# A change to a kernel

A Trainium2 kernel in raw Bass. Each change is traced through the code before it is run; then its result is given, and at the end why.

## The inputs

From the reference program:

~~~python
D_MODEL = 1024
BATCH = 1
SEQ = 256
DEPTH = 2
N_BRANCH = 4
HEAD_DIM = 64
BRANCH_WIDTH = D_MODEL // N_BRANCH
N_HEADS = BRANCH_WIDTH // HEAD_DIM
NORM_EPS = 1e-6
RW_DECAY_LORA = 64
RW_AAA_LORA = 64
RW_GATE_LORA = 128
RW_DECAY_SCALE = 0.606531
RW_LN_EPS = 64e-5
SB_BLOCK = 128
RET_CHUNK = 128
RET_GN_EPS = 1e-5
ROPE_BASE = 10000.0
CONV_WIDTH = 31
CONV_LN_EPS = 1e-5
D_FF = 2816
N_EXPERTS = 8
TOP_K = 2
D_FF_EXPERT = 1408
MOE_BLOCK = 256
RW_IN = 3 * BRANCH_WIDTH + RW_DECAY_LORA + RW_AAA_LORA + RW_GATE_LORA
SB_IN = 3 * BRANCH_WIDTH
RET_IN = 4 * BRANCH_WIDTH
CONV_IN = 2 * BRANCH_WIDTH
N_IN = RW_IN + SB_IN + RET_IN + CONV_IN
MIX_SPLITS = [RW_IN, RW_IN + SB_IN, RW_IN + SB_IN + RET_IN]
RW_SPLITS = [BRANCH_WIDTH, 2 * BRANCH_WIDTH, 3 * BRANCH_WIDTH,
             3 * BRANCH_WIDTH + RW_DECAY_LORA, 3 * BRANCH_WIDTH + RW_DECAY_LORA + RW_AAA_LORA]
N_A_LAYERS = DEPTH // 2
N_B_LAYERS = DEPTH - N_A_LAYERS
LRU_WIDTH = D_MODEL
LRU_HEADS = 8
def setup_inputs(seed=0):
    out = dict(first_inputs(seed))
    for name, value in second_inputs(seed + 1).items():
        if name != "x":
            out[name + "_2"] = value
    return out
def setup_inputs(seed=0):
    import zlib
    import numpy as np
    out = dict(_drawn_inputs(seed))
    spreads = {}
    factors = {'rw_k_k': 3.069,
     'rw_ln_b': 8.0,
     'conv_b': 4.878,
     'conv_ln_b': 8.0,
     'a_norm_2': 5.052,
     'a_gate_b_2': 8.0,
     'kv_norm_2': 8.0,
     'k_norm_2': 8.0,
     'cmp_pos_2': 28.139,
     'cmp_b1_2': 51.428,
     'cmp_b2_2': 37.368,
     'b_norm_2': 8.0,
     'b_gate_b_2': 64.0,
     'q_norm_2': 8.0,
     'f_norm_2': 3.169}
    for name, (base, spread) in spreads.items():
        noise = np.random.default_rng([zlib.crc32(name.encode()), seed]).standard_normal(out[name].shape)
        drawn = base * np.exp(spread * noise) if base else spread * noise
        out[name] = __import__('jax').numpy.asarray(drawn.astype(out[name].dtype))
    for name, factor in factors.items():
        out[name] = (out[name] * factor).astype(out[name].dtype)
    return out
~~~

## The kernel

This version passes the check below. Parts that the changes do not touch are left out, as marked.

~~~python
from contextlib import ExitStack
import numpy as np
import concourse.bass as bass
from concourse import mybir
F32 = mybir.dt.float32
F32R = mybir.dt.float32r
I32 = mybir.dt.int32
U32 = mybir.dt.uint32
ALU = mybir.AluOpType
ACT = mybir.ActivationFunctionType
AX = mybir.AxisListType.X
P = 128
T = 256
TT = T // P
D = 1024
KT = D // P
HD = 64
NH = 4
NHQ = 16
G = 4
# ... lines 21 to 25 left out
LN_EPS = 1e-5
TAPS = 31
TAPS2 = 4
# ... lines 29 to 35 stand in the diff
HID = 256
NEG = -1e30
LEVELS = 7
# ... lines 39 to 43 left out
SLAB = 4096
RING = 3
IN_SLABS, OUT_SLABS = 6, 3
EXPERT_SLABS = IN_SLABS + OUT_SLABS
HALF_SLAB = SLAB // 2
OUT_UNIT = 2 * IN_SLABS
OUT_UNITS = 2 * OUT_SLABS
UNITS = [*range(FT), *range(OUT_UNIT, OUT_UNIT + OUT_UNITS)]
SPLIT_BUFS = 3
# ... lines 53 to 57 left out
    place, at = {}, 0
# ... lines 59 to 81 left out
        at, n = CONSTS[name]
# ... lines 83 to 130 left out
def parameter_array(a):
    c = np.zeros((P, N_PARAMS), np.float32)
    def put(name, v, rows=slice(0, P)):
        at, n = PARAMS[name]
# ... lines 135 to 161 left out
    w2 = a["cmp_w2_2"].reshape(2, 2, P, HD)
# ... lines 163 to 171 left out
def weight_stream(a):
    slabs = []
    def add(w):
        w = w.reshape(P, -1)
        slab = np.zeros((P, SLAB), np.float32)
        slab[:, :w.shape[1]] = w
        slabs.append(slab)
    def rows(w):
        return w.reshape(-1, P, w.shape[-1]).transpose(1, 0, 2)
    def wide(w):
        for n in range(0, w.shape[1], 512):
            cut = w[:, n:n + 512]
            if cut.shape[1] < 512:
                cut = np.concatenate([cut, np.zeros((cut.shape[0], 512 - cut.shape[1]), np.float32)], 1)
            add(rows(cut))
    def expert(w1, w3, w2):
        for f in range(0, FE, 2 * P):
            pad = np.zeros((D, max(0, f + 2 * P - FE)), np.float32)
            cut = rows(np.concatenate([w1[:, f:f + 2 * P], pad, w3[:, f:f + 2 * P], pad], 1))
# ... lines 191 to 196 stand in the diff
        order = [w[:, 0:rw], w[:, rw:rw + 512], w[:, sb:sb + 512],
                 w[:, rw + 512:sb], w[:, sb + 512:sb + 768], w[:, sb + 768:ret], w[:, ret:]]
        wide(np.concatenate(order, 1))
        for i in range(4):
            wide(a["w_gate"][l, i])
        for i in range(0, 4, 2):
            add(rows(np.concatenate([a["w_branch"][l, b] for b in BRANCH_ORDER[i:i + 2]])))
        wide(a["w_out"][l])
        if l == 0:
            for h in range(2):
                s = slice(h * FE, h * FE + FE)
# ... lines 208 to 214 stand in the diff
            w = a["f_w_in_2"][l]
            expert(w[:, :2 * FE][:, s], w[:, 2 * FE:][:, s], a["f_w_out_2"][l][s])
    wide(a["a_w_in_2"][0])
    add(a["a_gate_w_2"][0].transpose(2, 0, 1, 3))
# ... lines 219 to 231 left out
        self.sem, self.names, self.count = sem, names, 0
    def at(self, name, rnd=0):
        return rnd * len(self.names) + self.names.index(name) + 1
    def mark(self, ins, name, rnd=0):
# ... lines 236 to 241 left out
        self.eng, self.sem, self.count = eng, sem, 0
# ... lines 243 to 245 left out
    def run(self, ins, steps=None, name=None, rnd=0):
        if steps is None:
            self.count += 1
            ins.then_inc(self.sem, 1)
            self.eng.wait_ge(self.sem, self.count)
        else:
            self.eng.wait_ge(steps.sem, steps.mark(ins, name, rnd))
def build(nc, stream, consts_in, params_in, x_in, out):
    n_slabs = stream.shape[0]
    assert EXPERT_SLABS % RING == 0
    with ExitStack() as ctx:
        def sb(name, shape, dt=F32):
            return ctx.enter_context(nc.sbuf_tensor(name, shape, dt))
        def sem(name):
            return ctx.enter_context(nc.semaphore(name))
# ... lines 261 to 263 left out
        ring = sb("ring", [P, RING, SLAB])
        consts = sb("consts", [P, N_CONSTS])
        params = sb("params", [P, N_PARAMS])
        small = sb("small", [P, 256])
        router_gates = sb("router_gates", [P, TT, NE])
        crowded = sb("crowded", [P, 1], I32)
        top_index = sb("top_index", [P, TT, 8], U32)
        glu = sb("glu", [P, 2, T])
        with ExitStack() as shared:
            def split_operand(name, shape, dt=F32R):
                return shared.enter_context(nc.sbuf_tensor(name, shape, dt))
            w_hi = split_operand("w_hi", [P, SPLIT_BUFS, HALF_SLAB])
            w_lo = split_operand("w_lo", [P, SPLIT_BUFS, HALF_SLAB])
# ... lines 277 to 282 stand in the diff
            at, n = CONSTS[name]
            return consts[:, at:at + n]
        def par(name, i=0, n=1, rows=slice(0, P)):
            at, _ = PARAMS[name]
            return params[rows, at + i:at + i + n]
        def w(at, *dims, rows=slice(0, P)):
            n = 1
            for d in dims:
                n *= d
            ap = work[rows, at:at + n]
            return ap if len(dims) == 1 else ap.rearrange(
                "p (a b) -> p a b" if len(dims) == 2 else "p (a b c) -> p a b c", **dict(zip("abc", dims)))
        def bank(b, n=1, rows=slice(0, P)):
            return banks[rows, b:b + n, :].rearrange("p a b -> p (a b)")
        def grid(ap, a):
            return ap.rearrange("p (a b) -> p a b", a=a)
# ... lines 299 to 305 left out
        PT, VT, BR, SIG, MATS, INV, MX = 0, 5632, 6656, 8704, 16896, 20992, 25088
# ... lines 307 to 310 left out
        MERGED = SIG + 512 * 4 * BRANCH_ORDER[0]
        pT = w(PT, 22, T)
# ... lines 313 to 324 stand in the diff
        loaded = sem("loaded")
        landed = [sem(f"landed{i}") for i in range(RING)]
        slab_used = sem("slab_used")
# ... lines 328 to 353 left out
        glu_full, glu_silu, glu_done = sem("glu_full"), sem("glu_silu"), sem("glu_done")
        ffn_added = sem("ffn_added")
        input_half, input_hi, input_lo = sem("input_half"), sem("input_hi"), sem("input_lo")
        unit_hi, unit_lo = sem("unit_hi"), sem("unit_lo")
        hidden_hi, hidden_lo = sem("hidden_hi"), sem("hidden_lo")
# ... lines 359 to 367 stand in the diff
        lru_conv = sem("lru_conv")
        LR_V = Steps(sem("lru_vector"), "rate", "square0", "done0", "square1", "done1")
# ... lines 370 to 385 left out
        FIRST_EXPERT = {"dense": 0, "moe": 2, "f0": 2 + NE, "f1": 4 + NE}
        MIX, REC, ATT = 7 + 8 + 2 + 2, 4 + 1 + 2, 3 + 2 + 2 + 2
# ... lines 388 to 393 stand in the diff
        TASKS = [(g, a, b) for g in range(G) for a in range(TT) for b in range(2)]
        def at_s(k):
# ... lines 396 to 403 left out
        def wait_unit_free(eng, name, h, u):
            before, part = u - SPLIT_BUFS, 2 * SPLIT[name] + h
            if before >= OUT_UNIT:
                eng.wait_ge(out_used, part * OUT_UNITS + before - OUT_UNIT + 1)
            elif before >= 0:
                eng.wait_ge(glu_full, (FIRST_EXPERT[name] + h) * FT + min(before, FT - 1) + 1)
            elif part:
                eng.wait_ge(out_used, part * OUT_UNITS + before + 1)
# ... lines 412 to 417 left out
        def _(sp):
# ... lines 419 to 421 left out
            def load_slab(slot, n, cols=SLAB):
                sp.dma_start(ring[:, slot % RING, 0:cols], stream[n, :, 0:cols]).then_inc(landed[slot % RING], 16)
            def singles(first, last):
                for n in range(first, last):
                    if n >= RING:
                        sp.wait_ge(slab_used, n + 1 - RING)
                    load_slab(n, n)
            def parts(first, count):
                with sp.Fori(0, count) as e:
                    for j in range(EXPERT_SLABS):
                        sp.wait_ge(slab_used, e * EXPERT_SLABS + (first + j + 1 - RING))
# ... lines 433 to 443 left out
            sp.wait_ge(ffn_added, 4 * (FIRST_EXPERT["f1"] + 2) + 1)
# ... lines 445 to 447 left out
        def _(pool):
            def ffn_split(name):
                for h in range(2):
                    for t in range(FT):
                        pool.wait_ge(glu_done, (h + FIRST_EXPERT[name]) * FT + t + 2)
                        n = (h + 2 * SPLIT[name]) * FT + t + 1
                        pool.tensor_copy(g_hi[:, t, :], hidden[:, t, :]).then_inc(hidden_hi, 1)
# ... lines 455 to 460 stand in the diff
                RW_G.mark(pool.memset(w(MATS, 4096), 0.0), "zeroed", l)
                pool.wait_ge(RW_V.sem, RW_V.at("mats1", l))
                for n in range(LEVELS):
# ... lines 464 to 466 left out
                    mask = consts[:, at + n * P:at + n * P + P].unsqueeze(1).to_broadcast([P, 8, P])
                    RW_G.mark(pool.tensor_tensor(w(LEVEL_AT, 8, P), w(MATS, 8, P), mask, ALU.mult),
# ... lines 469 to 474 stand in the diff
        def _(act):
            chain = Chain(act, a_chain)
            run = chain.run
            def f(out_, in_, func, **kw):
                return act.activation(out_, in_, func, **kw)
            def norm(n):
# ... lines 481 to 488 left out
                for a in range(TT):
                    if n in (2, 4, 6):
                        after = FIRST_EXPERT[{2: "moe", 4: "f0", 6: "f1"}[n]]
                        act.wait_ge(ffn_added, 4 * after + 1 - 2 * (TT - 1 - a))
# ... lines 493 to 505 left out
            def win(l, halves):
                for q in halves:
                    act.wait_ge(win_full, 13 * l + q + 1)
                    src = banks[:, 6 + q % 2, :]
                    if q < 8:
                        dst = w(PT + 512 * q, 512)
                    elif q < 10:
                        dst = vt[:, q - 8, :]
                    else:
                        dst = w(PT + 512 * (q - 2), 512)
                    chain.to(f(dst, src, ACT.Copy), win_out, 13 * l + q + 1)
            def gate(l, n):
                act.wait_ge(gate_full, 16 * l + n + 1)
                f(w(SIG + 512 * n, 512), banks[:, 6 + n % 2, :], ACT.Sigmoid).then_inc(gate_out, 1)
# ... lines 520 to 602 left out
            def split_unit(name, h, u):
                first = FIRST_SLAB[name] + h * EXPERT_SLABS
                n = first + u // 2
                act.wait_ge(landed[n % RING], 16 * (n // RING + 1))
                wait_unit_free(act, name, h, u)
                f(w_hi[:, u % SPLIT_BUFS, 0:unit_cols(u)], unit_of_ring(u, first), ACT.Copy).then_inc(unit_hi, 1)
            def split_input(n, i):
# ... lines 610 to 613 left out
                f(h_hi[:, 4 * i:4 * i + 4, :], hT[:, 4 * i:4 * i + 4, :], ACT.Copy).then_inc(input_hi, 1)
            def ffn_split(name, n, gain):
# ... lines 616 to 619 left out
                for h in range(2):
                    for t in range(FT):
                        act.wait_ge(glu_full, (h + FIRST_EXPERT[name]) * FT + t + 1)
                        act.wait_ge(glu_done, (h + FIRST_EXPERT[name]) * FT + t)
                        f(glu[:, t % 2, :], banks[:, 4 + t % 4, 0:T], ACT.Silu).then_inc(glu_silu, 1)
# ... lines 625 to 630 left out
            def ffn(name):
                first = FIRST_EXPERT[name]
                with act.Fori(0, N_PARTS[name]) as e:
                    for t in range(FT):
# ... lines 635 to 652 stand in the diff
                for q in range(8):
                    act.wait_ge(ain_full, q + 1)
                    src = banks[:, 4 + q % 4, :]
                    if q < 4:
                        ins = f(w(512 * q, 512), src, ACT.Gelu_apprx_tanh)
                    else:
                        dst = w(2048, KT, T + 4)[:, 2 * (q - 4):2 * (q - 4) + 2, 3:3 + T]
# ... lines 660 to 662 left out
                for i in range(2):
                    heads = range(4 * i, 4 * i + 4)
                    for h in heads:
                        act.wait_ge(ag_full, h + 1)
                        src = banks[:, 4 + h % 4, :]
# ... lines 668 to 680 left out
            def keys_and_queries():
                for n in range(2):
                    act.wait_ge(kv_full, n + 1)
                    src = grid(banks[:, 4 + n, :], 2)
                    dst = w(KC + 1024 * n, G, T)
# ... lines 686 to 717 left out
            def hidden_layer(v):
                act.wait_ge(KV_P.sem, KV_P.at(f"hidden{v}"))
# ... lines 720 to 736 left out
            def at_copy(k):
# ... lines 738 to 744 left out
                f(at_t(k)[:, 0:n], bank(4, 2)[:, 0:n], ACT.Copy).then_inc(at_copied, 1)
            def at_store(u):
                g, a = u // TT, u % TT
                act.wait_ge(at_out, u + 1)
                f(w(22016, KT, T)[:, 2 * g:2 * g + 2, a * P:a * P + P], grid(bank(6)[:, 0:2 * P], 2),
                  ACT.Copy).then_inc(at_stored, 1)
# ... lines 751 to 772 left out
                    act.wait_ge(RT_V.sem, RT_V.at("flag"))
# ... lines 774 to 789 left out
        def _(pe):
# ... lines 791 to 797 left out
            def mm(out_, lhsT, rhs, start=True, stop=True, **kw):
                return pe.matmul(out_, lhsT, rhs, start=start, stop=stop, **kw)
            pending = []
            def used(full, value):
                pending.append((full, value))
            def release():
                while pending:
                    pe.wait_ge(*pending.pop())
                    pe.sem_inc(slab_used, 1)
# ... lines 807 to 983 left out
                    pe.wait_ge(RW_A.sem, RW_A.at("rows", l))
# ... lines 985 to 1051 left out
                        pe.wait_ge(RW_A.sem, RW_A.at("w1", l))
# ... lines 1053 to 1122 left out
            def slab_of_part(e, j):
                n = slab[0] + j
                pe.wait_ge(landed[n % RING], e * (16 * EXPERT_SLABS // RING) + 16 * (n // RING + 1))
                return ring[:, n % RING, :]
            def split_mm(out_, lhsT, rhs, start, stop):
                mm(out_, lhsT[0], rhs[0], start, False)
                mm(out_, lhsT[0], rhs[1], False, False)
                return mm(out_, lhsT[1], rhs[0], False, stop)
            def ffn_split(name):
                first, first_part = FIRST_EXPERT[name], 2 * SPLIT[name]
                pe.wait_ge(input_lo, 2 * SPLIT[name] + 2)
                with pe.Fori(0, 2) as e:
                    for t in range(FT):
                        if t >= 4:
                            pe.wait_ge(glu_done, (e + first) * FT + t - 2)
# ... lines 1138 to 1144 left out
                        ins.then_inc(glu_full, 1)
                    pe.wait_ge(ffn_added, (e + first) * 4 + 1)
# ... lines 1147 to 1160 left out
                pe.wait_ge(slab_used, slab[0])
            def ffn(name):
                first = FIRST_EXPERT[name]
                release()
                with pe.Fori(0, N_PARTS[name]) as e:
                    for j in range(IN_SLABS):
                        s = slab_of_part(e, j)
# ... lines 1168 to 1177 stand in the diff
                    pe.wait_ge(ffn_added, (e + first) * 4 + 1)
                    for k in range(FT):
                        if k % 4 == 0:
                            s = slab_of_part(e, IN_SLABS + k // 4)
                        pe.wait_ge(glu_done, (e + first) * FT + k + 2)
                        for b in range(4):
                            at = (k % 4) * D + (b % 2) * 512
                            ins = mm(banks[:, b, :], w(k * T + (b // 2) * P, P), s[:, at:at + 512],
                                     k == 0, k == FT - 1)
                        release()
# ... lines 1188 to 1251 stand in the diff
                    for q in range(2):
                        fill(s, q, ain_full, ain_out, 0, 2 * c + q, q == 1)
                release()
# ... lines 1255 to 1269 left out
            def hidden_layer(v):
# ... lines 1271 to 1279 left out
                used(KV_P.sem, KV_P.at(f"hidden{v}"))
            def query(q):
# ... lines 1282 to 1288 left out
                if q % 2:
                    used(Q_P.sem, Q_P.at(f"full{q}"))
# ... lines 1291 to 1300 left out
            def keys_and_queries():
                for c in range(2):
                    s = take()
                    for q in range(2):
                        two_tiles(s, q, banks[:, 4 + 2 * c + q, :]).then_inc(kv_full, 1)
# ... lines 1306 to 1308 left out
                for a in range(TT):
                    pe.wait_ge(kv_out, a + 1)
                    token_tile(s, a, banks[:, 4 + a, :], hT).then_inc(kv_full, 1)
# ... lines 1312 to 1436 left out
                    pe.wait_ge(RT_V.sem, RT_V.at("chosen"))
# ... lines 1438 to 1445 left out
                    pe.wait_ge(RT_V.sem, RT_V.at("flag"))
# ... lines 1447 to 1465 left out
        def _(dve):
            chain = Chain(dve, v_chain)
            run = chain.run
            tt, ts, stt = dve.tensor_tensor, dve.tensor_scalar, dve.scalar_tensor_tensor
            MUL, ADD, SUB, MAX = ALU.mult, ALU.add, ALU.subtract, ALU.max
# ... lines 1471 to 1489 left out
            def ffn_split(name):
# ... lines 1491 to 1493 left out
                for h in range(2):
# ... lines 1495 to 1506 left out
                    for b in range(4):
                        xs = x[:, b // 2, (b % 2) * 512:(b % 2) * 512 + 512]
# ... lines 1509 to 1596 left out
                            run(dve.tensor_copy(w(at, 8, P), bc(const("ident"), 8)))
# ... lines 1598 to 1755 left out
            def project(r):
                for c in range(2):
                    dve.wait_ge(proj_full, 2 * r + c + 1)
                    for a in range(TT):
                        xs = x[:, a, 512 * c:512 * c + 512]
# ... lines 1761 to 1765 left out
            def route():
# ... lines 1767 to 1775 left out
                run(tt(small[:, 6:8], top[:, :, 1], top[:, :, 0], SUB), RT_V, "gap")
                dve.wait_ge(RT_A.sem, RT_A.at("exp"))
# ... lines 1778 to 1784 stand in the diff
                           ALU.is_equal, MUL))
                    run(ts(tmp, const("experts"), idx[:, a, 1:2], small[:, 10 + a:11 + a], ALU.is_equal, MUL))
                    run(tt(router_gates[:, a, :], router_gates[:, a, :], tmp, ADD))
                    run(ts(tmp, const("experts"), idx[:, a, 0:1], None, ALU.is_equal))
                    ins = stt(chosen[:, a, 0:NE], const("experts"), idx[:, a, 1:2], tmp, ALU.is_equal, ADD)
                    if a:
                        run(ins, RT_V, "chosen")
                    else:
                        run(ins)
                run(dve.tensor_copy(gate_of[:, :, 0:NE], router_gates[:, :, :]))
                dve.wait_ge(RT_P.sem, RT_P.at("slots"))
# ... lines 1796 to 1840 stand in the diff
                    for t in range(FT):
                        dve.wait_ge(glu_silu, (e + first) * FT + t + 1)
                        tt(w(t * T, T), glu[:, t % 2, :], banks[:, 4 + t % 4, T:2 * T], MUL).then_inc(glu_done, 1)
                    dve.wait_ge(slab_used, e * EXPERT_SLABS + LAST_MOE_SLAB)
                    dve.wait_ge(ffn_added, (e + first) * 4 + 1)
                    for b in range(4):
                        xs = x[:, b // 2, (b % 2) * 512:(b % 2) * 512 + 512]
                        stt(xs, banks[:, b, :], gates_[:, b // 2, bass.ds(e, 1)], xs, MUL, ADD).then_inc(ffn_added, 1)
                dve.wait_ge(ffn_added, 4 * (first + N_PARTS[name]) + 1)
# ... lines 1850 to 1909 left out
            def keys_and_queries():
# ... lines 1911 to 1915 left out
                for v in range(2):
                    src = w(KC + 1024 * v, G, T).rearrange("p g (n s) -> p s g n", s=CS)
# ... lines 1918 to 1976 left out
            def cmp_mask():
                dve.wait_ge(CA_P.sem, CA_P.at("scores"))
                for r in range(2):
                    for a in range(TT):
                        src = grid(bank(4 + r)[:, 8 * a * NC:8 * (a + 1) * NC], 8)
# ... lines 1982 to 2048 left out
~~~

## The check

Each version is built for the chip and then run in the instruction-level simulator with its race detector on. The run must end, and the outputs must be finite and agree with the reference within bounds. A version can fail by a data race, a semaphore race, a deadlock, NaN or inf, wrong values, a read of memory that it has not written, or a refusal by the build. The simulator fills memory that was never written with NaN and refuses most reads of bytes that still belong to an earlier tile. The race detector takes semaphore waits and drains, with what follows from them, as order. Queue order serves between TensorE's matmuls and transposes, except in the row-tile case below; on another engine it does not order a compute instruction's write after an earlier compute instruction's read, whatever the distance. It also counts as data races, when nothing orders them, two engines on one PSUM bank and 32-partition quadrant, reads included; two matmuls from different row tiles of one tiling mode into one bank and quadrant; and two Pool instructions in which different Q7 cores both read or both write the same 16 partitions, the cores being counted from each operand's start partition. A wait on an engine's compute instruction covers its earlier compute instructions. Most reads of SBUF or PSUM bytes last written under another tensor's name are refused, padding included.

## Change 1, to the kernel above

~~~diff
--- before.py
+++ after.py
@@ -29,7 +29,7 @@
 NE = 8
 FE = 1408
 FT = FE // P
-CAP = 96
+CAP = 128
 LRU_C = 8.0
 CB, CS = 32, 16
 NC = (T - CB) // CS + 1
@@ -191,6 +191,11 @@
             add(cut.reshape(P, KT, 2, 2, P).transpose(0, 3, 1, 2, 4))
         for f in range(0, FE, 4 * P):
             add(rows(w2[f:f + 4 * P]))
+    def token_expert(w1, w3, w2):
+        for f in range(0, FE, 2 * P):
+            add(rows(np.concatenate([w1[:, f:f + 2 * P], w3[:, f:f + 2 * P]], 1)))
+        for f in range(0, FE, 4 * P):
+            add(rows(w2[f:f + 4 * P]))
     for l in range(2):
         w = a["w_in"][l]
         rw, sb, ret = 1024, 1792, 2816
@@ -208,7 +213,7 @@
                 expert(a["ffn_w1"][0][:, s], a["ffn_w3"][0][:, s], a["ffn_w2"][0][s])
         else:
             for e in range(NE):
-                expert(a["moe_w1"][0, e], a["moe_w3"][0, e], a["moe_w2"][0, e])
+                token_expert(a["moe_w1"][0, e], a["moe_w3"][0, e], a["moe_w2"][0, e])
     def ffn(l):
         for h in range(2):
             s = slice(h * FE, h * FE + FE)
@@ -277,6 +282,7 @@
             h_hi, h_lo = split_operand("h_hi", [P, KT, T]), split_operand("h_lo", [P, KT, T])
             g_hi, g_lo = split_operand("g_hi", [P, FT, T]), split_operand("g_lo", [P, FT, T])
             hidden = split_operand("hidden", [P, FT, T], F32)
+            sel_turned = split_operand("sel_turned", [P, 2, TT * P])
         work = sb("work", [P, 27136])
         banks = ctx.enter_context(nc.psum_tensor("banks", [P, 8, 512], F32))
         def const(name, *index):
@@ -313,12 +319,16 @@
         vt = w(VT, TT, 512)
         br = w(BR, KT, T)
         sig = w(SIG, 4 * KT, T)
-        sel = w(3072, TT, CAP)
-        sel_gate = w(3264, TT, CAP)
-        sel_turned = w(3456, TT * P, rows=slice(0, CAP))
-        gathered = w(3712, KT, CAP)
-        result = w(4480, D, rows=slice(0, CAP))
-        chosen, slot, gate_of = (w(5504 + 32 * i, TT, 16) for i in range(3))
+        flat_hidden = hidden[:, :, :].rearrange("p a b -> p (a b)")
+        gathered = grid(flat_hidden[:, 0:KT * CAP], KT)
+        sel = grid(flat_hidden[:, 1024:1024 + TT * CAP], TT)
+        token_hidden = grid(flat_hidden[:, 1280:1280 + 4 * P], 2)
+        input_parts = (h_hi[:, 0:4, :].rearrange("p a (b s) -> p (a b) s", b=2),
+                       h_lo[:, 0:4, :].rearrange("p a (b s) -> p (a b) s", b=2))
+        result_parts = (h_hi[:, 4:8, :].rearrange("p a b -> p (a b)"), h_lo[:, 4:8, :].rearrange("p a b -> p (a b)"))
+        hidden_parts = (g_hi[:, :, :].rearrange("p a (b s) -> p (a b) s", b=2),
+                        g_lo[:, :, :].rearrange("p a (b s) -> p (a b) s", b=2))
+        chosen, slot, gate_of = (w(26112 + 32 * i, TT, 16) for i in range(3))
         KC, EXW, HIDN, KR, KD, VSW, QR, GA, KCM, VCM = 0, 2048, 3968, 4224, 6272, 8320, 9344, 11392, 11520, 11584
         HB, KSQ, QSQ = 12288, 14336, 16896
         Q_BANK = (6, 7, 4, 5)
@@ -359,9 +369,15 @@
         out_used = sem("out_used")
         RT_P = Steps(sem("router_products"), "logits", "slots")
         RT_V = Steps(sem("router_vector"), "gap", "chosen", "flag")
-        sp_selected, sp_inputs, sp_gathered = sem("sp_selected"), sem("sp_inputs"), sem("sp_gathered")
-        sp_result, sp_scattered, sp_added = sem("sp_result"), sem("sp_scattered"), sem("sp_added")
-        sp_copied, sp_turned = sem("sp_copied"), sem("sp_turned")
+        moe_hi, moe_lo, moe_low_share = sem("moe_hi"), sem("moe_lo"), sem("moe_low_share")
+        moe_used = sem("moe_used")
+        moe_selected, moe_gathered, moe_taken = sem("moe_selected"), sem("moe_gathered"), sem("moe_taken")
+        moe_input_hi, moe_input_lo = sem("moe_input_hi"), sem("moe_input_lo")
+        moe_sel_turned, moe_sel_copied, moe_slot_gate = sem("moe_sel_turned"), sem("moe_sel_copied"), sem("moe_slot_gate")
+        moe_silu, moe_glu = sem("moe_silu"), sem("moe_glu")
+        moe_turned, moe_hidden_hi, moe_hidden_lo = sem("moe_turned"), sem("moe_hidden_hi"), sem("moe_hidden_lo")
+        moe_result_hi, moe_result_lo = sem("moe_result_hi"), sem("moe_result_lo")
+        moe_scattered, moe_added = sem("moe_scattered"), sem("moe_added")
         RT_A = Steps(sem("router_scalar"), "exp")
         ain_full, ain_out = sem("ain_full"), sem("ain_out")
         ag_full, ag_out = sem("lru_gate_full"), sem("lru_gate_out")
@@ -388,6 +404,15 @@
         LAST_MOE_SLAB = 2 * MIX + 3 * EXPERT_SLABS
         FIRST_SLAB = {"dense": MIX, "f0": 2 * MIX + 10 * EXPERT_SLABS + REC,
                       "f1": 2 * MIX + 12 * EXPERT_SLABS + REC + ATT}
+        FIRST_MOE_SLAB = 2 * MIX + 2 * EXPERT_SLABS
+        MOE_UNITS = FT + OUT_UNITS
+        def moe_unit(g):
+            e, u = g // MOE_UNITS, g % MOE_UNITS
+            j, half_ = (u // 2, u % 2) if u < FT else (IN_SLABS + (u - FT) // 2, (u - FT) % 2)
+            cols = D if u == MOE_UNITS - 1 and FT % 2 else HALF_SLAB
+            return FIRST_MOE_SLAB + e * EXPERT_SLABS + j, half_ * HALF_SLAB, cols
+        def moe_low_cols(cols):
+            return cols * 3 // 4
         SPLIT = {"dense": 0, "f0": 1, "f1": 2}
         SPLIT_NORMS = {1: "dense", 5: "f0", 7: "f1"}
         N_PARTS = {"dense": 2, "moe": NE, "f0": 2, "f1": 2}
@@ -455,6 +480,18 @@
                         pool.wait_ge(hidden_hi, n)
                         pool.tensor_tensor(g_lo[:, t, :], hidden[:, t, :], g_hi[:, t, :].bitcast(F32),
                                            ALU.subtract).then_inc(hidden_lo, 1)
+            def experts_short():
+                for g in range(NE * MOE_UNITS):
+                    n, at, cols = moe_unit(g)
+                    c = moe_low_cols(cols)
+                    pool.wait_ge(moe_hi, g + 1)
+                    pool.tensor_tensor(w_lo[:, g % SPLIT_BUFS, c:cols], ring[:, n % RING, at + c:at + cols],
+                                       w_hi[:, g % SPLIT_BUFS, c:cols].bitcast(F32),
+                                       ALU.subtract).then_inc(moe_low_share, 1)
+                    if g + 1 == NE * MOE_UNITS or moe_unit(g + 1)[0] != n:
+                        pool.wait_ge(moe_lo, g + 1)
+                        pool.wait_ge(moe_low_share, g + 1)
+                        pool.sem_inc(slab_used, 1)
             for l in range(2):
                 if l:
                     pool.wait_ge(NORM_V.sem, NORM_V.at("diagonal", 2 * l))
@@ -469,6 +506,9 @@
                               f"M{n}", l)
                 if l == 0:
                     ffn_split("dense")
+            pool.wait_ge(RT_V.sem, RT_V.at("flag"))
+            with pool.If(pool.value_load(crowded[0:1, 0:1], min_val=0, max_val=1) == 0):
+                experts_short()
             ffn_split("f0")
             ffn_split("f1")
         @block.scalar
@@ -635,18 +675,67 @@
                         act.wait_ge(glu_full, (e + first) * FT + t + 1)
                         act.wait_ge(glu_done, (e + first) * FT + (t if t >= 2 else 1))
                         f(glu[:, t % 2, :], banks[:, 4 + t % 4, 0:T], ACT.Silu).then_inc(glu_silu, 1)
+            def moe_split(g):
+                if g >= NE * MOE_UNITS:
+                    return
+                n, at, cols = moe_unit(g)
+                act.wait_ge(landed[n % RING], 16 * (n // RING + 1))
+                if g >= SPLIT_BUFS:
+                    act.wait_ge(moe_used, g - SPLIT_BUFS + 1)
+                f(w_hi[:, g % SPLIT_BUFS, 0:cols], ring[:, n % RING, at:at + cols], ACT.Copy).then_inc(moe_hi, 1)
+            def moe_inputs(e):
+                if e >= NE:
+                    return
+                act.wait_ge(moe_taken, e + 1)
+                f(input_parts[0], gathered, ACT.Copy).then_inc(moe_input_hi, 1)
+                act.wait_ge(moe_sel_turned, e + 1)
+                if e >= 2:
+                    act.wait_ge(moe_scattered, 2 * e - 2)
+                f(sel_turned[:, e % 2, :], bank(3)[:, 0:TT * P], ACT.Copy).then_inc(moe_sel_copied, 1)
+            def moe_hidden(e, j):
+                s = IN_SLABS * e + j
+                n = 2 if j < IN_SLABS - 1 else 1
+                act.wait_ge(moe_turned, s + 1)
+                f(hidden_parts[0][:, FT * (e % 2) + 2 * j:FT * (e % 2) + 2 * j + n, :],
+                  grid(bank(2)[:, 256 * (s % 2):256 * (s % 2) + n * P], n), ACT.Copy).then_inc(moe_hidden_hi, 1)
+            def moe_silu_of(e, j):
+                s = IN_SLABS * e + j
+                n = 2 * P if j < IN_SLABS - 1 else P
+                act.wait_ge(moe_used, MOE_UNITS * e + min(2 * j + 2, FT))
+                if s >= 2:
+                    act.wait_ge(moe_glu, s - 1)
+                f(glu[:, s % 2, 0:n], banks[:, s % 2, 0:n], ACT.Silu).then_inc(moe_silu, 1)
+            def moe_result(e):
+                act.wait_ge(moe_used, MOE_UNITS * (e + 1))
+                act.wait_ge(moe_slot_gate, e + 1)
+                if e:
+                    act.wait_ge(moe_scattered, 2 * e)
+                f(result_parts[0], bank(4, 2), ACT.Copy, scale=small[:, 176 + e % 2:177 + e % 2]).then_inc(moe_result_hi, 1)
             def experts_short():
-                first = FIRST_EXPERT["moe"]
-                with act.Fori(0, NE) as e:
-                    for t in range(FT):
-                        act.wait_ge(glu_full, (e + first) * FT + t + 1)
-                        act.wait_ge(glu_done, (e + first) * FT + (t if t >= 2 else 1))
-                        f(glu[:, t % 2, 0:CAP], banks[:, 6 + t % 2, 0:CAP], ACT.Silu).then_inc(glu_silu, 1)
-                    act.wait_ge(sp_inputs, e + 2)
-                    act.wait_ge(sp_scattered, e + 1)
-                    f(grid(sel_turned, 2), banks[0:CAP, 4:6, 384:512], ACT.Copy).then_inc(sp_turned, 1)
-                    act.wait_ge(sp_result, e + 1)
-                    f(result, bank(0, 2, rows=slice(0, CAP)), ACT.Copy).then_inc(sp_copied, 1)
+                for g in range(SPLIT_BUFS):
+                    moe_split(g)
+                moe_inputs(0)
+                for e in range(NE):
+                    g = MOE_UNITS * e
+                    for j in range(IN_SLABS - 1):
+                        moe_split(g + 2 * j + 3)
+                        if j:
+                            moe_hidden(e, j - 1)
+                        moe_silu_of(e, j)
+                        moe_split(g + 2 * j + 4)
+                    moe_silu_of(e, IN_SLABS - 1)
+                    moe_hidden(e, IN_SLABS - 2)
+                    moe_split(g + 13)
+                    moe_hidden(e, IN_SLABS - 1)
+                    moe_split(g + 14)
+                    moe_split(g + 15)
+                    moe_inputs(e + 1)
+                    moe_split(g + 16)
+                    moe_split(g + 17)
+                    moe_split(g + 18)
+                    moe_result(e)
+                    moe_split(g + 19)
+                act.sem_inc(glu_silu, NE * FT)
             def lru():
                 run(f(small[:, 16:24], par("a_lambda", 0, KT), ACT.Abs))
                 run(f(small[:, 16:24], small[:, 16:24], ACT.Exp, scale=-1.0), LR_A, "lambda")
@@ -1168,10 +1257,11 @@
                         for t in range(2 * j, min(2 * j + 2, FT)):
                             if t >= 4:
                                 pe.wait_ge(glu_done, (e + first) * FT + t - 2)
+                            n = 4 * P if j < IN_SLABS - 1 else 2 * P
                             for m in range(2):
-                                c = (t % 2) * HALF_SLAB + m * P
+                                c = (t % 2) * P + m * n // 2
                                 ins = feature_tile(banks[:, 4 + t % 4, m * T:m * T + T],
-                                                   lambda k: s[:, k * 2 * P + c:k * 2 * P + c + P])
+                                                   lambda k: s[:, k * n + c:k * n + c + P])
                             ins.then_inc(glu_full, 1)
                             release()
                         used(glu_full, (e + first) * FT + min(2 * j + 2, FT))
@@ -1188,64 +1278,92 @@
                         if k % 4 == 3 or k == FT - 1:
                             ins.then_inc(slab_used, 1)
                 slab[0] += EXPERT_SLABS * N_PARTS[name]
-            def gather():
+            def moe_wait_unit(g):
+                pe.wait_ge(moe_lo, g + 1)
+                pe.wait_ge(moe_low_share, g + 1)
+            def moe_gather(e):
+                if e >= NE:
+                    return
+                pe.wait_ge(moe_selected, e + 1)
+                if e >= 2:
+                    pe.wait_ge(moe_added, 2 * e - 2)
                 for k in range(KT):
-                    o = bank(4 + k // 4)[:, (k % 4) * CAP:(k % 4) * CAP + CAP]
+                    o = bank(6 + k // 4)[:, (k % 4) * CAP:(k % 4) * CAP + CAP]
                     for a in range(TT):
                         ins = mm(o, scr[:, a * D + k * P:a * D + k * P + P], sel[:, a, :], a == 0, a == TT - 1)
-                return ins
-            def scatter():
-                for b in range(4):
-                    ins = mm(bank(b), sel_turned[:, (b // 2) * P:(b // 2) * P + P],
-                             result[:, (b % 2) * 512:(b % 2) * 512 + 512])
-                ins.then_inc(sp_scattered, 1)
+                ins.then_inc(moe_gathered, 1)
+                if e:
+                    pe.wait_ge(moe_sel_copied, e)
+                    pe.wait_ge(moe_slot_gate, e)
+                for a in range(TT):
+                    pe.transpose(bank(3)[:, a * P:a * P + P], sel[:, a, :], const("ident"))
+                for a in range(TT):
+                    ins = mm(bank(3)[:, TT * P:TT * P + 1], sel[:, a, :], gate_of[:, a, e:e + 1], a == 0, a == TT - 1)
+                ins.then_inc(moe_sel_turned, 1)
+            def moe_scatter(e, r):
+                pe.wait_ge(moe_result_lo, e + 1)
+                pe.wait_ge(moe_sel_copied, e + 1)
+                pe.wait_ge(moe_taken, min(e + 2, NE))
+                if r or e:
+                    pe.wait_ge(moe_added, 2 * e + r)
+                for h in range(2):
+                    for i in range(2):
+                        ins = mm(bank(6 + h), sel_turned[:, e % 2, r * P:r * P + P],
+                                 result_parts[i][:, h * 512:h * 512 + 512], i == 0, i == 1)
+                ins.then_inc(moe_scattered, 1)
+            def moe_turn(e, j):
+                s = IN_SLABS * e + j
+                pe.wait_ge(moe_glu, s + 1)
+                if s >= 2:
+                    pe.wait_ge(moe_hidden_lo, s - 1)
+                for c in range(2 if j < IN_SLABS - 1 else 1):
+                    at = 256 * (s % 2) + c * P
+                    ins = pe.transpose(bank(2)[:, at:at + P], token_hidden[:, s % 2, c * P:c * P + P], const("ident"))
+                ins.then_inc(moe_turned, 1)
             def experts_short():
-                first = FIRST_EXPERT["moe"]
-                pe.wait_ge(sp_selected, 1)
-                gather().then_inc(sp_gathered, 1)
-                with pe.Fori(0, NE) as e:
-                    pe.wait_ge(sp_inputs, e + 1)
+                moe_gather(0)
+                for e in range(NE):
+                    pe.wait_ge(moe_input_lo, e + 1)
                     for j in range(IN_SLABS):
-                        s = slab_of_part(e, j)
-                        for t in range(2 * j, min(2 * j + 2, FT)):
-                            if t >= 2:
-                                pe.wait_ge(glu_done, (e + first) * FT + t)
-                            for m in range(2):
-                                for k in range(KT):
-                                    at = (t % 2) * HALF_SLAB + k * 2 * P + m * P
-                                    ins = mm(banks[:, 6 + t % 2, m * P:m * P + CAP], s[:, at:at + P],
-                                             gathered[:, k, :], k == 0, k == KT - 1)
-                            ins.then_inc(glu_full, 1)
-                            release()
-                            if t == 5:
-                                pe.wait_ge(sp_copied, e + 1)
-                                pe.wait_ge(sp_turned, e + 1)
-                                scatter()
-                            if t == 8:
-                                pe.wait_ge(sp_selected, e + 2)
-                                gather()
-                                for a in range(TT):
-                                    ins = pe.transpose(banks[0:CAP, 4 + a, 384:512], sel_gate[:, a, :], const("ident"))
-                                ins.then_inc(sp_gathered, 1)
-                        used(glu_full, (e + first) * FT + min(2 * j + 2, FT))
-                    pe.wait_ge(sp_added, 4 * e + 5)
+                        s = IN_SLABS * e + j
+                        if s >= 2:
+                            pe.wait_ge(moe_glu, s - 1)
+                        units = 2 if j < IN_SLABS - 1 else 1
+                        n = units * 256
+                        for i in range(units):
+                            g = MOE_UNITS * e + 2 * j + i
+                            moe_wait_unit(g)
+                            for q in range(KT // units):
+                                k = q + i * (KT // units)
+                                ins = split_mm(banks[:, s % 2, 0:n], [v[:, k, :] for v in input_parts],
+                                               [v[:, g % SPLIT_BUFS, q * n:q * n + n] for v in (w_hi, w_lo)],
+                                               k == 0, k == KT - 1)
+                            ins.then_inc(moe_used, 1)
+                            if i == 0 and j:
+                                moe_turn(e, j - 1)
+                        if e and j in (1, 3):
+                            moe_scatter(e - 1, j // 2)
+                    if e:
+                        pe.wait_ge(moe_result_lo, e)
                     for k in range(FT):
-                        if k % 4 == 0:
-                            s = slab_of_part(e, IN_SLABS + k // 4)
-                        pe.wait_ge(glu_done, (e + first) * FT + k + 2)
+                        g = MOE_UNITS * e + FT + k // 2
+                        if k % 2 == 0:
+                            moe_wait_unit(g)
+                        pe.wait_ge(moe_hidden_lo, IN_SLABS * e + k // 2 + 1)
                         for b in range(2):
-                            at = (k % 4) * D + b * 512
-                            ins = mm(bank(b, rows=slice(0, CAP)), w(k * CAP, CAP), s[:, at:at + 512],
-                                     k == 0, k == FT - 1)
-                        release()
-                        if k % 4 == 3:
-                            ins.then_inc(slab_used, 1)
-                    ins.then_inc(sp_result, 1)
-                    pe.wait_ge(sp_result, e + 1)
-                    pe.sem_inc(slab_used, 1)
-                pe.wait_ge(sp_copied, NE + 1)
-                pe.wait_ge(sp_turned, NE + 1)
-                scatter()
+                            at = (k % 2) * D + b * 512
+                            ins = split_mm(bank(4 + b), [v[:, FT * (e % 2) + k, :] for v in hidden_parts],
+                                           [v[:, g % SPLIT_BUFS, at:at + 512] for v in (w_hi, w_lo)],
+                                           k == 0, k == FT - 1)
+                        if k % 2 or k == FT - 1:
+                            ins.then_inc(moe_used, 1)
+                        if k == 1:
+                            moe_turn(e, IN_SLABS - 1)
+                        if k == 3:
+                            moe_gather(e + 1)
+                for r in range(TT):
+                    moe_scatter(NE - 1, r)
+                pe.sem_inc(glu_full, NE * FT)
             def lru():
                 for c in range(4):
                     s = take()
@@ -1778,7 +1896,7 @@
                 run(ts(small[:, 8:10], small[:, 4:6], 1.0, None, ADD))
                 run(dve.reciprocal(small[:, 8:10], small[:, 8:10]))
                 run(tt(small[:, 10:12], small[:, 8:10], small[:, 4:6], MUL))
-                run(dve.memset(w(5504, 96), 0.0))
+                run(dve.memset(w(26112, 96), 0.0))
                 for a in range(TT):
                     tmp = small[:, 160:160 + NE]
                     run(ts(router_gates[:, a, :], const("experts"), idx[:, a, 0:1], small[:, 8 + a:9 + a],
@@ -1796,45 +1914,99 @@
                 run(dve.tensor_copy(slot[:, :, 0:NE], grid(bank(1)[:, 0:2 * NE], 2)))
                 run(dve.tensor_reduce(small[:, 12:13], bank(1)[:, 2 * NE:3 * NE], AX, MAX))
                 run(ts(crowded[:, :], small[:, 12:13], float(CAP), None, ALU.is_gt), RT_V, "flag")
-            def select(dst, weight, e):
+            def moe_select(e):
+                if e >= NE:
+                    return
+                if e:
+                    dve.wait_ge(moe_sel_turned, e)
                 for a in range(TT):
-                    ins = ts(dst[:, a, :], const("slots"), slot[:, a, bass.ds(e, 1)], weight[:, a, bass.ds(e, 1)],
-                             ALU.is_equal, MUL)
-                return ins
-            def take_inputs():
-                src = banks[:, 4:6, 0:4 * CAP].rearrange("p b (k s) -> p b k s", k=4)
+                    ins = ts(sel[:, a, :], const("slots"), slot[:, a, e:e + 1], chosen[:, a, e:e + 1], ALU.is_equal, MUL)
+                ins.then_inc(moe_selected, 1)
+            def moe_split(g):
+                if g >= NE * MOE_UNITS:
+                    return
+                n, at, cols = moe_unit(g)
+                c = moe_low_cols(cols)
+                dve.wait_ge(moe_hi, g + 1)
+                tt(w_lo[:, g % SPLIT_BUFS, 0:c], ring[:, n % RING, at:at + c],
+                   w_hi[:, g % SPLIT_BUFS, 0:c].bitcast(F32), SUB).then_inc(moe_lo, 1)
+            def moe_take(e):
+                if e >= NE:
+                    return
+                dve.wait_ge(moe_gathered, e + 1)
                 gain = par("norm_ffn1", 0, KT).rearrange("p (b k) -> p b k", b=2).unsqueeze(3)
-                tt(gathered.rearrange("p (b k) s -> p b k s", b=2), src, gain.to_broadcast([P, 2, 4, CAP]),
-                   MUL).then_inc(sp_inputs, 1)
-            def add_scattered(e):
-                dve.wait_ge(sp_scattered, e + 1)
-                dve.wait_ge(sp_added, 4 * e + 1)
-                for b in range(4):
-                    xs = x[:, b // 2, (b % 2) * 512:(b % 2) * 512 + 512]
-                    tt(xs, xs, bank(b), ADD).then_inc(sp_added, 1)
+                if e:
+                    dve.wait_ge(moe_input_lo, e)
+                tt(gathered.rearrange("p (b k) s -> p b k s", b=2),
+                   banks[:, 6:8, :].rearrange("p b (k s) -> p b k s", k=4),
+                   gain.to_broadcast([P, 2, 4, CAP]), MUL).then_inc(moe_taken, 1)
+                dve.wait_ge(moe_sel_turned, e + 1)
+                dve.tensor_copy(small[:, 176 + e % 2:177 + e % 2], bank(3)[:, TT * P:TT * P + 1]).then_inc(moe_slot_gate, 1)
+            def moe_inputs(e):
+                if e >= NE:
+                    return
+                dve.wait_ge(moe_input_hi, e + 1)
+                tt(input_parts[1], gathered, input_parts[0].bitcast(F32), SUB).then_inc(moe_input_lo, 1)
+            def moe_glu_of(e, j):
+                s = IN_SLABS * e + j
+                n = 2 * P if j < IN_SLABS - 1 else P
+                dve.wait_ge(moe_silu, s + 1)
+                if s >= 2:
+                    dve.wait_ge(moe_turned, s - 1)
+                tt(token_hidden[:, s % 2, 0:n], glu[:, s % 2, 0:n], banks[:, s % 2, n:2 * n], MUL).then_inc(moe_glu, 1)
+            def moe_hidden(e, j):
+                s = IN_SLABS * e + j
+                n = 2 if j < IN_SLABS - 1 else 1
+                at = FT * (e % 2) + 2 * j
+                dve.wait_ge(moe_hidden_hi, s + 1)
+                tt(hidden_parts[1][:, at:at + n, :], grid(bank(2)[:, 256 * (s % 2):256 * (s % 2) + n * P], n),
+                   hidden_parts[0][:, at:at + n, :].bitcast(F32), SUB).then_inc(moe_hidden_lo, 1)
+            def moe_result(e):
+                dve.wait_ge(moe_result_hi, e + 1)
+                stt(result_parts[1], bank(4, 2), small[:, 176 + e % 2:177 + e % 2], result_parts[0].bitcast(F32),
+                    MUL, SUB).then_inc(moe_result_lo, 1)
+            def moe_add(e, r):
+                dve.wait_ge(moe_scattered, 2 * e + r + 1)
+                if e:
+                    dve.wait_ge(moe_added, 2 * e)
+                tt(x[:, r, :], x[:, r, :], bank(6, 2), ADD).then_inc(moe_added, 1)
             def experts_short():
-                first = FIRST_EXPERT["moe"]
-                dve.memset(result, 0.0).then_inc(sp_copied, 1)
-                dve.memset(sel_turned, 0.0).then_inc(sp_turned, 1)
-                dve.memset(small[:, 13:14], 0.0).then_inc(sp_added, 1)
-                select(sel, chosen, 0).then_inc(sp_selected, 1)
-                dve.wait_ge(sp_gathered, 1)
-                take_inputs()
-                with dve.Fori(0, NE) as e:
-                    dve.wait_ge(sp_gathered, e + 1)
-                    select(sel_gate, gate_of, e)
-                    select(sel, chosen, e + 1).then_inc(sp_selected, 1)
-                    for t in range(FT):
-                        dve.wait_ge(glu_silu, (e + first) * FT + t + 1)
-                        tt(w(t * CAP, CAP), glu[:, t % 2, 0:CAP], banks[:, 6 + t % 2, P:P + CAP], MUL)\
-                            .then_inc(glu_done, 1)
-                        if t == 6:
-                            add_scattered(e)
-                    dve.wait_ge(sp_gathered, e + 2)
-                    take_inputs()
-                add_scattered(NE)
-                dve.wait_ge(sp_added, 4 * NE + 5)
-                dve.sem_inc(ffn_added, 4 * NE)
+                moe_select(0)
+                moe_split(0)
+                moe_take(0)
+                moe_split(1)
+                moe_inputs(0)
+                moe_select(1)
+                moe_split(2)
+                for e in range(NE):
+                    g = MOE_UNITS * e
+                    for j in range(IN_SLABS - 1):
+                        moe_split(g + 2 * j + 3)
+                        if j:
+                            moe_hidden(e, j - 1)
+                        moe_glu_of(e, j)
+                        moe_split(g + 2 * j + 4)
+                        if e and j in (1, 3):
+                            moe_add(e - 1, j // 2)
+                    moe_glu_of(e, IN_SLABS - 1)
+                    moe_hidden(e, IN_SLABS - 2)
+                    moe_split(g + 13)
+                    moe_hidden(e, IN_SLABS - 1)
+                    moe_split(g + 14)
+                    moe_split(g + 15)
+                    moe_take(e + 1)
+                    moe_inputs(e + 1)
+                    moe_select(e + 2)
+                    moe_split(g + 16)
+                    moe_split(g + 17)
+                    moe_split(g + 18)
+                    moe_result(e)
+                    moe_split(g + 19)
+                for r in range(TT):
+                    moe_add(NE - 1, r)
+                    dve.wait_ge(moe_added, 2 * NE - 1 + r)
+                    dve.sem_inc(ffn_added, 2 if r else 4 * NE - 2)
+                dve.sem_inc(glu_done, NE * FT)
             def ffn(name, gates_):
                 first = FIRST_EXPERT[name]
                 with dve.Fori(0, N_PARTS[name]) as e:
~~~

### Trace

1. The diff, hunk by hunk.
   - `CAP` goes 96 to 128.
   - `token_expert` gives a MoE slab the layout [k][w1 256 | w3 256].
   - `sel_turned` becomes an F32R tensor [P, 2, 256].
   - `gathered`, `sel` and `token_hidden` move into `hidden`. Input, result and hidden parts are views of `h_*` and `g_*`. `chosen`, `slot` and `gate_of` go to work 26112.
   - The `sp_*` semaphores give way to `moe_*` ones, and `moe_unit` and `moe_low_cols` are added.
   - Pool gets `experts_short`: the top quarter of each low part, and `slab_used`.
   - ACT makes the high copies, the silu, the `sel_turned` copy from bank 3, hidden parts from bank 2 and results from banks 4-5.
   - PE: `ffn` gets new indices. The short path uses banks 0-1 (products), 2 (turns), 3 (turned selection and slot gate), 4-5 (output) and 6-7 (gather, scatter).
   - DVE gets the matching low parts, selection, gate copy and additions.

2. Space and overlay. The shared operands come to 49152 + 16384 + 22528 + 11264 = 99328 bytes. With 2048 more they reach 101376 bytes, or 25344 words. They sit in a stack that closes before `work` (27136 words, 108544 bytes) is allocated, so `work` still spans them. Do the router tables collide? Words 26112 to 26207 lie above 25344, so `gate_of` is read under its own name. In `hidden`, 0:1024, 1024:1280 and 1280:1792 are disjoint and end below 2816. This closes.

3. Units. FT = 11 and OUT_UNITS = 6, so MOE_UNITS = 17.
   - u=0 is slab 0, half 0, k 0..3 at n=512.
   - u=9 is slab 4, half 1.
   - u=10 is slab 5, where numpy clips w1 and w3 to 128 columns each, so 8 × 256 = 2048 words fill one unit.
   - u=16 is slab 8 at offset 2048 with 1024 columns, which is k=10.

   In crowded `ffn`, t=1, m=1 reads k*512 + 128 + 256, which is w3's second tile. At t=10, c = m*128 with n=256. The indices agree.

4. Closing counts. ACT norm 4 needs `ffn_added` at 39 for a=0 and 41 for a=1. At MoE entry the count is 4*2+1 = 9. DVE adds 4*8-2 = 30, giving 39, then 2, giving 41. Its waits are `moe_added` 15 and 16, matching `moe_add(7,0)` and `moe_add(7,1)`. `glu_full`, `glu_silu` and `glu_done` each get 88 from their usual engine. These match.

5. Startup. ACT makes high parts 0..2, then waits `moe_taken` 1. DVE does `moe_select(0)`, `moe_split(0)` and then `moe_take(0)`, which needs `moe_gathered` 1. PE does `moe_gather(0)` after `moe_selected` 1. No cycle appears, so the first trip gets through.

6. Bank 3, first trip. PE writes columns 0:256 with two transposes and column 256 with two matmuls, then increments `moe_sel_turned` to 1. It is read in two places:
   - ACT: `act.wait_ge(moe_sel_turned, e + 1)`, then `f(sel_turned[:, e % 2, :], bank(3)[:, 0:TT * P], ACT.Copy)`.
   - DVE: `dve.wait_ge(moe_sel_turned, e + 1)`, then `dve.tensor_copy(small[:, 176 + e % 2:177 + e % 2], bank(3)[:, TT * P:TT * P + 1])`.

   Both operands cover 128 partitions of one 2 KiB bank. Is one engine held for the other? Before its copy ACT has waited for `moe_taken` 1, which DVE's multiply posts ahead of the gate copy. That wait covers nothing later on DVE. ACT does not wait `moe_slot_gate` until `moe_result`. DVE has waited `moe_gathered` and `moe_sel_turned`, both from PE, and never waits `moe_sel_copied`. Neither read is ordered with the other. The PSUM page of the Trainium skill says ScalarE and VectorE reads in the same bank and quadrant collide even at disjoint columns. The check counts reads too.

7. Later trips. At e=1 PE waits for `moe_sel_copied` 1 and `moe_slot_gate` 1 before rewriting bank 3, so the PE writes are safe. At e=2 ACT also waits `moe_scattered` 2, still a PE event. At e=7 the pair has the same form. The two reads stay unordered on all eight trips.

8. Bank 2. The halves alternate by s%2 but share one bank. Can PE's turn s meet the reads of s-1? For s=1 PE waits `moe_glu` 2. DVE places `moe_hidden(e, 0)` before `moe_glu_of(e, 1)`, and that step waited for ACT's copy, so order follows. At s=5 the order flips: `moe_glu_of(e, IN_SLABS - 1)` precedes `moe_hidden(e, IN_SLABS - 2)` on DVE. PE's turn 5, issued at k=1, has waited `moe_glu` 6, `moe_hidden_lo` 4 and, for k 0 and 1, `moe_hidden_lo` 1. ACT's and DVE's reads for s=4 are `moe_hidden_lo` 5, which nothing awaits before the turn. This is a second unordered pair on one bank.

9. Banks 0-1. Silu reads after `moe_used`, and the DVE multiply follows `moe_silu`. PE refills after `moe_glu` s-1. Banks 4-5: ACT reads, then DVE after `moe_result_hi`, and PE waits `moe_result_lo` e. Banks 6-7: gather waits `moe_added` 2e-2. In trip e that gather follows the scatter of e-1 on PE, whose r=1 waited `moe_added` 2e-1, and DVE's last addition of e-1 is count 2e. For e=1, `moe_gather(2)` after k=3 waits for `moe_selected` 3. DVE issues `moe_select(2)` in its trip 0, before `moe_add(0, 1)`, and the gather's other wait is `moe_added` 2. That wait covers both additions, so this bank pair closes.

10. `slab_used`. Pool's last `sem_inc` follows its waits for unit 135, while PE waits only `moe_lo` and `moe_low_share`. PE's next increment comes in `lru`'s release, and no printed line orders the two. The lines around the PE call are left out, so this remains a possible later semaphore race.

11. Forecast. Step 6 is met in the first MoE expert on every schedule: ACT and DVE read bank 3 behind the same PE increment with no wait between them. Step 8 is another of the same kind near the end of each expert, and step 10 is later and less certain. Arithmetic and layout look sound, so the expected report is a PSUM bank conflict. The remaining doubt is whether an omitted line switches the path.

Verdict before the run: it fails with a data race (chance of passing: 6 in 100).

### Result

The version failed with a data race.

~~~text
PsumBankConflict: PSUM bank conflict (core 0): Activation READ(banks) and the earlier DVE READ(banks) both use PSUM bank 3, partitions 0-31, and nothing orders them: the earlier instruction is DVE instruction #520 and engine Activation is only synchronized with DVE instructions through #519.
Prior Instruction I-13063 : DVE TensorCopy wait:S[moe_sel_turned]>=1 out=[dt.float32@small_set+176:[[256, 128], [1, 1]]] in=[dt.float32@banks_set+1792:[[4096, 128], [1, 1]]]  update:S[moe_slot_gate]++1
Current Instruction I-1914 : ACT Activation wait:S[moe_sel_turned]>=1 out=[dt.float32r@sel_turned_set:[[512, 128], [1, 256]]] in=[dt.float32@banks_set+1536:[[4096, 128], [1, 256]], 0, 1, 0] func=ActivationFunctionType.Copy  update:S[moe_sel_copied]++1
~~~

## Trying a fix

Step 6 found this fault: prior I-13063 is DVE's gate copy at banks+1792 (bank 3, column 256), current I-1914 ACT's copy at +1536, both behind moe_sel_turned 1, with ACT synchronized only through #519. One read must await the other; ACT's can. Steps 8 and 10 need waits too.

~~~diff
--- before.py
+++ after.py
@@ -689,5 +689,5 @@
                 act.wait_ge(moe_taken, e + 1)
                 f(input_parts[0], gathered, ACT.Copy).then_inc(moe_input_hi, 1)
-                act.wait_ge(moe_sel_turned, e + 1)
+                act.wait_ge(moe_slot_gate, e + 1)
                 if e >= 2:
                     act.wait_ge(moe_scattered, 2 * e - 2)
@@ -1315,6 +1315,6 @@
                 s = IN_SLABS * e + j
                 pe.wait_ge(moe_glu, s + 1)
-                if s >= 2:
-                    pe.wait_ge(moe_hidden_lo, s - 1)
+                if s:
+                    pe.wait_ge(moe_hidden_lo, s)
                 for c in range(2 if j < IN_SLABS - 1 else 1):
                     at = 256 * (s % 2) + c * P
@@ -1364,4 +1364,6 @@
                 for r in range(TT):
                     moe_scatter(NE - 1, r)
+                pe.wait_ge(moe_added, TT * NE)
+                pe.wait_ge(slab_used, FIRST_MOE_SLAB + NE * EXPERT_SLABS)
                 pe.sem_inc(glu_full, NE * FT)
             def lru():
~~~

ACT's copy now follows DVE's gate copy, whose own wait is on PE; what DVE and PE await from ACT before it is posted ahead of ACT's copy, so no cycle forms. Turn s waits for both reads of turn s - 1; turn 5 needs count 5, posted without it. PE leaves after 16 additions and Pool's last slab_used. That total, 72 above FIRST_MOE_SLAB, likely holds but hangs if a left-out release is still pending. Left-out reuse of small or work remains a doubt. Chance of passing: 77 in 100.

The patched version passed the check.

The pass bears out all three hunks together, none of them alone, and the patched version was not run on a chip. ACT's new wait cures the reported fault and gives up the overlap of the two reads. "One read must await the other" is too strong: separate banks or one engine would do. The slab wait answers a guess at left-out lines, and no printed line needs the wait for 16 additions, which holds PE back from the code that follows.

## Why change 1 failed

The PSUM page of the Trainium skill decides it: ScalarE and VectorE reads collide in one bank and 32-partition quadrant, disjoint columns included. Before the change the two engines also shared banks, but `act.wait_ge(sp_inputs, e + 2)` put ACT's copy after DVE's multiply.

A chip would be harmed when the reads overlap: the page measured status 1004 and mostly wrong read data. This version was not run on a chip, so whether the two reads would overlap there is not known.

The trace in hindsight. Step 6 decided it, down to the `moe_taken` wait that stops one DVE instruction short. Step 8's second conflict recounts: turn 5 waits for `moe_glu` 6 and `moe_hidden_lo` 4, while the reads of turn 4 end at `moe_hidden_lo` 5. No message names it, since the first run stopped earlier; the patched version closes it by waiting for `moe_hidden_lo` s. Step 10 rested on left-out lines, and the pass of the patched version, which waits there, does not show that the wait was needed. Step 11's doubt about an omitted switch is settled: the failing run reached the short path.

To carry over. When a change packs two small results into one PSUM bank and wakes ScalarE and VectorE with the same semaphore count, look for waits that order one read after the other, since disjoint columns do not separate them; different banks or quadrants would. A wait on an engine's earlier instruction does not cover its next one.
